# A change to a kernel

A Trainium2 kernel in Tile. Each change is traced through the code before it is run; then its result is given, and at the end why.

## The inputs

From the reference program:

~~~python
D_MODEL = 1024
BATCH = 1
SEQ = 256
DEPTH = 4
N_MIXERS = 3
EPS = 1e-6
D_FF = -(-8 * D_MODEL // (3 * 256)) * 256
FOURIER_GROUP = 128
N_FOURIER_GROUPS = D_MODEL // FOURIER_GROUP
S5_GROUP = 16
S5_GROUPS = D_MODEL // S5_GROUP
S5_STATE = 64
S5_DT_MIN = 1e-3
S5_DT_MAX = 1e-1
HEAD_DIM = 64
HEADS_PER_GROUP = D_MODEL // HEAD_DIM
DILATED_GROUPS = ((128, 1), (512, 4), (2048, 16))
N_ATTN_GROUPS = len(DILATED_GROUPS)
N_ATTN_HEADS = N_ATTN_GROUPS * HEADS_PER_GROUP
QKV_WIDTH = N_ATTN_GROUPS * 3 * HEADS_PER_GROUP * HEAD_DIM
ATTN_OUT = HEADS_PER_GROUP * HEAD_DIM
NUM_BUCKETS = 32
MAX_DISTANCE = 1024
N_LAYERS_A = (DEPTH + 2) // 3
N_LAYERS_B = (DEPTH + 1) // 3
N_LAYERS_C = DEPTH // 3
DEPTH_2 = 2
SSD_HEADS = 16
SSD_HEAD_DIM = 64
D_SSD = SSD_HEADS * SSD_HEAD_DIM
SSD_GROUPS = 2
SSD_STATE = 128
SSD_CONV = 4
SSD_CHUNK = 256
CONV_DIM = D_SSD + 2 * SSD_GROUPS * SSD_STATE
ATT_HEADS = 8
ATT_HEAD_DIM = 128
D_ATT = ATT_HEADS * ATT_HEAD_DIM
IDX_HEADS = 8
def setup_inputs(seed=0):
    out = dict(first_inputs(seed))
    for name, value in second_inputs(seed + 1).items():
        if name != "x":
            out[name + "_2"] = value
    return out
def setup_inputs(seed=0):
    import zlib
    import numpy as np
    out = dict(_drawn_inputs(seed))
    spreads = {}
    factors = {'s5_lambda_re': 34.821,
     'attn_q_gain': 4.033,
     'attn_k_gain': 4.183,
     'norm_ffn1_2': 5.644,
     'norm_mix_2': 2.824,
     'conv_b_2': 11.276,
     'ssd_norm_2': 19.682,
     'norm_ffn2_2': 7.997,
     'final_norm_2': 8.055,
     'd_skip_2': 8.0}
    for name, (base, spread) in spreads.items():
        noise = np.random.default_rng([zlib.crc32(name.encode()), seed]).standard_normal(out[name].shape)
        drawn = base * np.exp(spread * noise) if base else spread * noise
        out[name] = jnp.asarray(drawn.astype(out[name].dtype))
    for name, factor in factors.items():
        out[name] = (out[name] * factor).astype(out[name].dtype)
    return out
~~~

## The kernel

This version passes the check below. Parts that the changes do not touch are left out, as marked.

~~~python
import math
from contextlib import ExitStack
import numpy as np
import concourse.bass as bass
import concourse.tile as tile
from concourse import mybir
from concourse._compat import with_exitstack
F32 = mybir.dt.float32
F32R = mybir.dt.float32r
I32 = mybir.dt.int32
AF = mybir.ActivationFunctionType
OP = mybir.AluOpType
AX = mybir.AxisListType
P = 128
T = 256
D = 1024
NT = T // P
KC = D // P
FF = 2816
EPS = 1e-6
SLAB = 1024
RATE = 2.6
TOPK = 3
HEADS = 2
DSA = 1
STEPS = 6
XN = 4
RAWB = 4
SPB = 4
# ... lines 30 to 36 stand in the diff
CT = 4
CU = 2
QT = 5
IK = 3
OB = 0
OS = 2
OR = 6
QD = 7
AE = 4
ISM = 1000
EA = 11
UNITS = (None, 0, 1, 2, None, 3)
ATTN_OUT = ((0, 0), (0, 1), (0, 2), (1, 0), (1, 1), (0, 3), (1, 2), (1, 3))
MIX_ORDER = tuple("qi bc x0 z0 x1 z1 q0 k0 v0 q1 k1 v1".split())
MIX_OUT = tuple(c for g in (0, 4, 2, 6) for k in (g, g + 1) for c in (2 * k, 2 * k + 1))
class Task:
    def __init__(self, fn, delay):
        self.fn, self.left, self.done = fn, delay, False
    def cancel(self):
        self.fn = lambda: None
class Sched:
    def __init__(self):
        self.tasks = []
    def defer(self, fn, delay):
        t = Task(fn, delay)
        self.tasks.append(t)
        return t
    def pace(self, fns, every, wait=0):
        return [self.defer(f, wait + every * (i + 1)) for i, f in enumerate(fns)]
    def pipeline(self, n, stages, every, wait=0):
        def step(s):
            def f():
                for fn, lag in sorted(stages, key=lambda x: -x[1]):
                    if 0 <= s - lag < n:
                        fn(s - lag)
            return f
        return self.pace([step(s) for s in range(n + stages[-1][1])], every, wait)
    def join(self, n, fn, delay):
        left = [n]
        def arrive():
            left[0] -= 1
            if left[0] == 0:
                self.defer(fn, delay)
        return arrive
    def _run(self, t):
        self.tasks.remove(t)
        t.fn()
        t.done = True
    def tick(self):
        for t in list(self.tasks):
            t.left -= 1
        for t in sorted(self.tasks, key=lambda t: t.left):
            if t.left <= 0 and not t.done:
                self._run(t)
    def _next(self):
        return min(self.tasks, key=lambda t: t.left)
    def require(self, task):
        while not task.done:
            self._run(self._next())
    def require_in(self, tasks, k):
        while k in tasks and tasks[k] is None:
            self._run(self._next())
        if k in tasks:
            self.require(tasks[k])
    def flush(self):
        while self.tasks:
            self._run(self._next())
class Weights:
    def __init__(self, nc, pool, raw_bufs, split_bufs, ahead):
        self.nc, self.pool = nc, pool
        self.raw_bufs, self.split_bufs, self.ahead = raw_bufs, split_bufs, ahead
        self.specs, self.raw, self.ready = [], {}, {}
        self.n_dma = self.n_split = self.n_used = 0
        self.on_split = None
    def add(self, ap):
        self.specs.append(ap)
    def _dma(self):
        i = self.n_dma
        ap = self.specs[i]
        w = ap.shape[1]
# ... lines 117 to 120 left out
    def _split(self):
# ... lines 122 to 124 left out
        r = self.raw.pop(i)
# ... lines 126 to 128 left out
        self.nc.scalar.activation(hi[:, :w], r, AF.Copy)
# ... lines 130 to 145 left out
    def take(self):
# ... lines 147 to 151 left out
        return self.ready.pop(i)
# ... lines 153 to 156 left out
def tile_two_blocks(ctx: ExitStack, tc: tile.TileContext, A, out, upto=None, taps=None):
# ... lines 158 to 162 left out
    small = ctx.enter_context(tc.tile_pool(name="small", bufs=4))
# ... lines 164 to 169 left out
    def big(dt, name):
        return arena.tile([P, 2048], dt, tag="A", name=name)
    def tmp(dt=F32, name="tmp", n=512):
        return temps.tile([P, n], dt, tag="B", name=name, bufs=BB) if n == 512 else \
            temps.tile([P, n], dt, tag=f"B{n}", name=name, bufs=4)
    def acc():
        return accp.tile([P, 512], F32, tag="acc", name="acc")
    def aux():
        return auxp.tile([P, 512], F32, tag="aux", name="aux")
# ... lines 179 to 240 left out
    def product(ps, lhs, rhs, start, stop):
        nc.tensor.matmul(ps, lhs.hi, rhs.hi, start=start, stop=False, skip_group_check=True)
        nc.tensor.matmul(ps, lhs.hi, rhs.lo, start=False, stop=False, skip_group_check=True)
        nc.tensor.matmul(ps, lhs.lo, rhs.hi, start=False, stop=stop, skip_group_check=True)
# ... lines 245 to 260 left out
    class Normed:
# ... lines 262 to 277 left out
        def squares(self, h):
            for t in range(NT):
                j = tmp(name="sq")
# ... lines 281 to 294 left out
        def transposes(self, h):
            if self.hi is None:
                self.hi, self.lo = big(F32R, "xhi"), big(F32R, "xlo")
            for kk in range(2):
                ps = aux()
# ... lines 300 to 305 left out
                for u in range(2):
                    kc = h * 4 + kk * 2 + u
                    s = slice(kc * T, (kc + 1) * T)
                    parts.append((self.hi[:, s], self.lo[:, s], ps[:, u * T:(u + 1) * T],
                                  gains[:, self.col * KC + kc:self.col * KC + kc + 1]))
                for hi, _, p, g in parts:
                    nc.scalar.activation(hi, p, AF.Copy, scale=g)
                for hi, lo, p, g in parts:
                    nc.vector.scalar_tensor_tensor(lo, p, g, hi.bitcast(F32), OP.mult, OP.subtract)
        def chunk(self, kc, t):
            S.require(self.tasks[kc // 4])
            s = slice(kc * T + t * P, kc * T + (t + 1) * P)
            return Pair(self.hi[:, s], self.lo[:, s])
        def chunk_by_parity(self, kc, t):
            S.require(self.tasks[kc // 4])
            s = slice(kc * T + 1 - t, (kc + 1) * T, 2)
            return Pair(self.hi[:, s], self.lo[:, s])
    def slab_step(pss, src, k0, slab, first, last):
        hi, lo = slab
        order = [(kk, t) for kk in range(2) for t in range(NT)]
        for i, (kk, t) in enumerate(sorted(order, key=lambda v: v[1]) if last else order):
            rhs = Pair(hi[:, kk * 512:(kk + 1) * 512], lo[:, kk * 512:(kk + 1) * 512])
            product(pss[t], src(k0 + kk, t), rhs, first and kk == 0, last and kk == 1)
            if i % 2 == 1:
                S.tick()
    def in_proj(xn, nblk, evict, src=None, after_head=None, bank=lambda b: acc()):
        head = {}
        for b, s in order_in(nblk):
            if b not in head:
                head[b] = [bank(b) for _ in range(NT)]
            slab_step(head[b], src(b) if src else xn.chunk, 2 * s, W.take(), s == 0, s == 3)
            if s == 3:
                evict(b, head.pop(b))
                if b == 1 and after_head is not None:
                    after_head()
    def out_proj(src, nk, scale, xn, order=None):
        n, ps = nk // 2, {}
        for h, s in order or [(h, s) for h in range(2) for s in range(n)]:
            if s == 0:
                ps[h] = [acc() for _ in range(NT)]
            slab_step(ps[h], src, 2 * s, W.take(), s == 0, s == n - 1)
# ... lines 347 to 351 left out
    class Chunks:
        def __init__(self, n):
            self.tiles = [(big(F32R, "yhi"), big(F32R, "ylo")) for _ in range(-(-n // 8))]
            self.tasks = {}
        def parts(self, k, n=1):
            hi, lo = self.tiles[k // 8]
            s = slice(k % 8 * T, (k % 8 + n) * T)
            return Pair(hi[:, s], lo[:, s])
        def put(self, k, n, ps):
            p = self.parts(k, n)
            nc.scalar.activation(p.hi, ps, AF.Copy)
            nc.vector.tensor_tensor(p.lo, ps, p.hi.bitcast(F32), OP.subtract)
        def __call__(self, k, t):
            S.require_in(self.tasks, k)
            hi, lo = self.tiles[k // 8]
            s = slice(k % 8 * T + t * P, k % 8 * T + (t + 1) * P)
            return Pair(hi[:, s], lo[:, s])
    def ffn(xn, scale, nxt):
        hT = Chunks(22)
        waiting = []
        def trans(blocks):
            pts = []
            for b, hb in blocks:
                pt = aux()
# ... lines 376 to 382 left out
        def evict(b, ps):
            hb = tmp(name="hb")
            for t in range(NT):
                s = tmp(name="silu", n=256)
# ... lines 387 to 391 left out
            if b % 2 == 1 or b == 10:
# ... lines 393 to 395 left out
                for c, _ in blocks:
# ... lines 397 to 399 left out
    def fourier(xn, nxt):
# ... lines 401 to 407 left out
        for q in range(4):
            pss = [(aux if q == 2 else acc)() for _ in range(NT)]
# ... lines 410 to 414 left out
            for t in range(NT):
                if q == 0:
                    ys[t] = Pair(big(F32R, "yfhi"), big(F32R, "yflo"))
                hi, lo = ys[t].hi[:, q * 512:(q + 1) * 512], ys[t].lo[:, q * 512:(q + 1) * 512]
                r = xn.rstd[:, t:t + 1]
                nc.scalar.activation(hi, pss[t], AF.Copy, scale=r)
# ... lines 421 to 424 left out
        for q in range(4):
            ps = acc()
            for u in range(2):
                g = 2 * q + u
                for i, (t, c) in enumerate(((t, c) for t in range(NT) for c in range(2))):
                    s = slice(g * 256 + c * P, g * 256 + (c + 1) * P)
                    m = slice((t * 2 + c) * 256, (t * 2 + c + 1) * 256)
# ... lines 432 to 438 left out
    def bias_vectors():
        rb = tmp(name="rb")
        nc.gpsimd.dma_start(rb[:33, :48], A["rel_bias"])
        vec = dram.tile([16, 1024], F32, name="vec")
        oh = [tmp(name="hot") for _ in range(2)]
        for j in range(2):
            nc.gpsimd.dma_start(oh[j][:33], A["bucket_hot"][:, j * 512:(j + 1) * 512])
        def sums(j):
            ps = aux()
            if j == 0:
                nc.tensor.matmul(ps[:16], rb[:33, :16], oh[0][:33], start=True, stop=True)
            else:
                for g in (1, 2):
                    c = slice((g - 1) * 256, g * 256)
                    nc.tensor.matmul(ps[:16, c], rb[:33, 16 * g:16 * g + 16], oh[1][:33, c],
                                     start=True, stop=True)
            row = tmp(name="row")
# ... lines 456 to 461 left out
        return bass.AP(tensor=v.tensor, offset=ap[:, 255:256].offset,
                       ap=[v.ap[0]] + [[-s, n] for s, n in v.ap[1:]])
    def attention(xn, nxt):
# ... lines 465 to 473 left out
        def permuted_rstd():
            ps = aux()
            for t in range(NT):
                for h in range(2):
                    nc.tensor.matmul(ps[64 * h:64 * h + 64, t:t + 1], ident[:, 1 - t::2], xn.rstd[:, h:h + 1],
                                     start=t == 0, stop=True, skip_group_check=True, tile_position=(0, 64 * h))
# ... lines 480 to 482 left out
        def qk_tile(u, g):
            if g == 0:
                qk[u, 0] = big(F32, "qk01")
            elif g == 2 and (u, 1) not in qk:
                qk[u, 1] = big(F32, "qk2")
            return qk[u, g // 2][:, g % 2 * 1024:(g % 2 + 1) * 1024]
        def v_tile(half, g):
            if g == 0:
                vt[half] = big(F32, "v01")
            elif g == 2 and (2 * half, 1) not in qk:
                qk[2 * half, 1] = big(F32, "qk2")
            t = vt[half][:, g * 1024:(g + 1) * 1024] if g < 2 else qk[2 * half, 1][:, 1024:2048]
            return t.rearrange("p (t c) -> p t c", t=NT)
        def evict(b, ps):
            half, u, g = unit_block(b)
            if u is None:
# ... lines 499 to 501 left out
                for t in range(NT):
                    r = xn.rstd[:, t:t + 1] if g == 0 else rk[:, t:t + 1]
                    nc.scalar.activation(v[:, t], ps[t], AF.Copy, scale=r)
# ... lines 505 to 508 left out
            js, qn = [tmp(name="qsq") for _ in range(NT)], []
# ... lines 510 to 530 left out
            dst = qk_tile(u, g)
            def trans():
                for w in range(2):
                    pt = aux()
# ... lines 535 to 538 left out
                    for j in range(2):
                        o = dst[:, w * 512 + j * T:w * 512 + (j + 1) * T]
# ... lines 541 to 547 left out
                        nc.scalar.activation(o, i, AF.Copy, scale=gq[:, w * 3 + g:w * 3 + g + 1])
# ... lines 549 to 551 left out
        def load_bias(j):
            bias[j] = big(F32, "bias")
# ... lines 554 to 558 left out
        def scores(u, hp, t):
            if t == 1 and hp == 0:
                load_bias(u * 2 + 1)
            pss = [aux(), aux()]
# ... lines 563 to 566 left out
            for g, kt, n in order:
                for e in range(2):
                    m = qk[u, g // 2][64 * e:64 * e + 64, g % 2 * 1024:(g % 2 + 1) * 1024]
                    at = 512 + hp * T + kt * P * (n == 128)
                    nc.tensor.matmul(pss[e][:, col:col + n], m[:, hp * T + t * P:hp * T + (t + 1) * P],
                                     m[:, at:at + n], start=True, stop=True)
                col += n
            state[u, hp, t] = pss, [tmp(name="sc") for _ in range(2)], \
                [small.tile([P, 4], F32, tag="st", name="st", bufs=10) for _ in range(2)]
# ... lines 576 to 579 left out
        def exps(u, hp, t):
            for _, s, st in zip(*state[u, hp, t]):
                nc.scalar.activation(s, s, AF.Exp, scale=-1.0, bias=st[:, 0:1], accum_out=st[:, 2:3])
        def divide(u, hp, t):
            for _, s, st in zip(*state[u, hp, t]):
                nc.vector.reciprocal(st[:, 3:4], st[:, 2:3])
            for _, s, st in zip(*state[u, hp, t]):
                nc.gpsimd.tensor_scalar(s, s, st[:, 3:4], None, OP.mult)
        def probs(u, hp, t):
            pts = []
            for s in state[u, hp, t][1]:
                pt = aux()
# ... lines 592 to 595 left out
        def evict_probs(u, hp, t):
            pTs = []
            for pt in state[u, hp, t]:
                pTs.append(tmp(name="pT"))
                nc.scalar.activation(pTs[-1], pt, AF.Copy)
            state[u, hp, t] = pTs
        def values(u, hp, t):
# ... lines 603 to 605 left out
            po = aux()
            for j, (g, kt) in enumerate(keys):
                for e, pT in enumerate(state[u, hp, t]):
                    c = u % 2 * 256 + (2 * hp + e) * 64
                    nc.tensor.matmul(po[64 * e:64 * e + 64, :P], v_tile_of(u // 2, g)[:, kt, c:c + 64],
                                     pT[:, j * P:(j + 1) * P], start=j == 0, stop=j == 3,
                                     skip_group_check=True, tile_position=(0, 64 * e))
            state[u, hp, t] = po
        def put(u, hp, t):
            p, po = oT.parts(2 * u + hp), state.pop((u, hp, t))[:, :P]
            nc.scalar.activation(backwards(p.hi)[:, t], po, AF.Copy)
# ... lines 617 to 635 left out
        def src(b):
# ... lines 637 to 640 left out
        in_proj(xn, 18, evict, src)
# ... lines 642 to 684 left out
    def transposed(src, widths=128):
        ps = aux()
        for j, v in enumerate(src):
            nc.tensor.transpose(ps[:, j * P:(j + 1) * P], v, ident)
        return ps
    def mixer(xn, nxt, li):
        yT = Chunks(16)
        rows = small.tile([P, 48], F32, tag="rows", name="rows", bufs=2)
        nc.gpsimd.dma_start(rows, bass.AP(tensor=A["ssd_rows"].tensor, offset=A["ssd_rows"].offset + li * 48,
# ... lines 694 to 696 left out
        V = {}
# ... lines 698 to 704 left out
        def small_block():
            hi, lo = W.take()
            ps = aux()
            for kc in range(KC):
                S.require(xn.tasks[kc // 4])
                s = slice(kc * 88, (kc + 1) * 88)
# ... lines 711 to 713 left out
            raw = tmp(name="smallT", n=256)
            nc.vector.tensor_copy(raw[:88], ps[:88, :T])
            def natural():
                pt = aux()
# ... lines 718 to 720 left out
            def index_key(pt):
                n = small.tile([P, NT, 88], F32, tag="nat", name="nat", bufs=2)
                kk = tmp(name="kidx", n=256)
# ... lines 724 to 736 left out
        def index_keys():
            ps = transposed([V["kk"][:, t * P:(t + 1) * P] for t in range(NT)])
            kT = tmp(name="kiT", n=256)
            nc.scalar.activation(kT, ps[:, :T], AF.Copy)
# ... lines 741 to 743 left out
        def index_queries(ps):
            q = []
            for t in range(NT):
                v = tmp(name="qi")
                nc.scalar.activation(v, ps[t], AF.Copy, scale=xn.rstd[:, t:t + 1])
                rope(v.rearrange("p (h e) -> p h e", h=8), t, 16, 8)
                q.append(v)
            V["qiT"] = big(F32, "qiT")
            def trans():
                for j in range(2):
                    pt = transposed([q[t][:, (2 * j + u) * P:(2 * j + u + 1) * P]
                                     for u in range(2) for t in range(NT)])
                    nc.scalar.activation(V["qiT"][:, j * 512:(j + 1) * 512], pt, AF.Copy)
            S.defer(trans, 3)
        def index_scores(t, h0):
            n = (t + 1) * P
            per = 512 // n
            if h0 == 0:
                V["sc", t] = tmp(name="iscore", n=256)
            sc = V["sc", t]
            wi = V["wi"]
            banks = [aux(), aux()]
# ... lines 766 to 771 left out
            rs = [tmp(name="relu") for _ in range(2)]
# ... lines 773 to 798 left out
        def key_masks():
            for t in range(NT):
                n = (t + 1) * P
                sc = V.pop(("sc", t))
# ... lines 803 to 807 left out
        def conv_block(b, ps):
            nat = []
            for t in range(NT):
                v = tmp(name="xbc")
                nc.scalar.activation(v, ps[t], AF.Copy, scale=xn.rstd[:, t:t + 1])
                nat.append(v)
            def trans(j):
                pt = transposed([nat[t][:, (2 * j + u) * P:(2 * j + u + 1) * P]
                                 for u in range(2) for t in range(NT)])
                i = tmp(name="xbcT")
                nc.scalar.activation(i, pt, AF.Copy)
                c = tmp(name="conv")
# ... lines 820 to 832 left out
            def gated(j, c):
# ... lines 834 to 836 left out
                else:
                    if j == 0:
                        V["bc"] = big(F32, "bc")
# ... lines 840 to 844 left out
        def x_natural(ch, c):
            if "x" not in V:
                V["x"] = big(F32, "xnat")
            pt = transposed([c[:, u * T + t * P:u * T + (t + 1) * P] for t in range(NT) for u in range(2)])
            nc.scalar.activation(V["x"].rearrange("p (t c) -> p t c", t=NT)[:, :, ch * P:(ch + 2) * P],
                                 pt.rearrange("p (t c) -> p t c", t=NT), AF.Copy)
            if ch % 4 == 2:
                heads_ready()
        def gate(b, ps):
            if "z" not in V:
                V["z"] = big(F32, "z")
# ... lines 856 to 860 left out
        def steps():
# ... lines 862 to 864 left out
            def decay():
                nc.vector.tensor_tensor(v, d, rows[:, None, :16].to_broadcast([P, NT, 16]), OP.add)
                nc.vector.scalar_tensor_tensor(e, v, -1.0, v, OP.mult, OP.min)
                nc.scalar.activation(e, e, AF.Exp)
                nc.scalar.activation(ea, rows[:, 16:32], AF.Exp)
# ... lines 870 to 886 left out
            def sums():
                V["cs_ps"] = ps = aux()
# ... lines 889 to 892 left out
            def keep():
                V["cs"] = small.tile([P, 32], F32, tag="cs", name="cs", bufs=2)
                nc.vector.tensor_copy(V["cs"], V.pop("cs_ps")[:, :32])
            def turn():
                V["cs_ps"] = ps = aux()
                for t in range(NT):
                    nc.tensor.transpose(ps[:16, t * P:(t + 1) * P], V["cs"][:, t * 16:(t + 1) * 16], ident)
            def spread():
                r = tmp(name="csT", n=256)
                nc.vector.tensor_copy(r[:16], V.pop("cs_ps")[:16, :T])
                dr = dram.tile([16, T], F32, name="cs_d", tag="cs_d", bufs=2)
                nc.gpsimd.dma_start(dr, r[:16])
                for g in range(2):
                    V["csb", g] = big(F32, "csb")
# ... lines 907 to 909 left out
            for fn, at in ((decay, 2), (ratio, 4), (lambda: series((15, 13, 11, 9)), 6), (softplus, 8), (sums, 12),
                           (keep, 14), (turn, 16), (spread, 18)):
                S.defer(fn, STEPS + at)
        def similar():
            bc = V["bc"]
            banks = [aux() for _ in range(2)]
# ... lines 916 to 930 left out
        def heads(g):
            e, po = {}, {}
            keys = ((slice(0, T), slice(0, T)), (slice(T, T + P), slice(P, T)))
            def fade(h):
                csb = V["csb", h // 8][:, h % 8 * T:(h % 8 + 1) * T]
                e[h] = tmp(name="seg")
# ... lines 937 to 940 left out
            def weigh(h):
                for k, (o, _) in enumerate(keys):
                    nc.vector.scalar_tensor_tensor(e[h][:, o], e[h][:, o], V["dt"][:, k, h:h + 1],
                                                   V["cb", h // 8][:, o], OP.mult, OP.mult)
            def mix(h):
                m = e.pop(h)
                po[h] = ps = aux()
# ... lines 948 to 951 left out
            def collect(h):
                y, v = (V[n].rearrange("p (t c) -> p t c", t=NT)[:, :, h * 64:(h + 1) * 64] for n in ("y", "x"))
                nc.vector.scalar_tensor_tensor(y, v, rows[:, 32 + h:33 + h],
                                               po.pop(h)[:, :128].rearrange("p (t c) -> p t c", t=NT),
                                               OP.mult, OP.add)
            if "y" not in V:
                V["y"] = big(F32, "y")
# ... lines 959 to 964 left out
        def normalize(g):
            s = slice(g * 512, (g + 1) * 512)
# ... lines 967 to 972 left out
            def squares():
                for t in range(NT):
                    j = tmp(name="ysq")
# ... lines 976 to 980 left out
            def apply():
                for t in range(NT):
                    y = V["y"][:, t * D + g * 512:t * D + (g + 1) * 512]
                    nc.scalar.activation(y, y, AF.Copy, scale=st["r"][:, t:t + 1])
# ... lines 985 to 989 left out
        def ssd_chunks(j):
            pt = transposed([V["y"][:, t * D + (2 * j + u) * P:t * D + (2 * j + u + 1) * P]
                             for u in range(2) for t in range(NT)])
            for u in range(2):
# ... lines 994 to 997 left out
                nc.scalar.activation(p.hi, i, AF.Copy, scale=g)
                nc.vector.scalar_tensor_tensor(p.lo, i, g, p.hi.bitcast(F32), OP.mult, OP.subtract)
        def qk_block(u, w, ps):
            nat = []
            for t in range(NT):
                v = tmp(name="qnat")
                nc.scalar.activation(v, ps[t], AF.Copy, scale=xn.rstd[:, t:t + 1])
                rope(v.rearrange("p (h e) -> p h e", h=4), t, 0, 16)
                nat.append(v)
            if w == 0:
                V["qk", u] = big(F32, "dqk")
            dst = V["qk", u][:, w * 1024:(w + 1) * 1024]
            def trans():
                for j in range(2):
                    pt = transposed([nat[t][:, (2 * j + k) * P:(2 * j + k + 1) * P]
                                     for k in range(2) for t in range(NT)])
                    nc.scalar.activation(dst[:, j * 512:(j + 1) * 512], pt, AF.Copy)
            return S.defer(trans, QT)
        def v_block(u, ps):
            if u == 0:
                V["v"] = big(F32, "dv")
            for t in range(NT):
                nc.scalar.activation(V["v"][:, u * 1024 + t * 512:u * 1024 + (t + 1) * 512], ps[t], AF.Copy,
# ... lines 1021 to 1023 left out
            cols = ((0, slice(0, P)), (1, slice(P, 3 * P)))
            def scores(h):
                sc[h] = ps, s, st = aux(), tmp(name="dsc"), small.tile([P, 8], F32, tag="dst", name="dst", bufs=6)
# ... lines 1027 to 1045 left out
            def probs(h):
                s = sc.pop(h)[1]
                po[h] = transposed([s[:, j * P:(j + 1) * P] for j in range(3)])
            def evict_probs(h):
                pt, po[h] = po[h], tmp(name="dpT")
                nc.scalar.activation(po[h][:, :384], pt[:, :384], AF.Copy)
            def values(h):
                pT = po[h]
                po[h] = ps = aux()
# ... lines 1055 to 1058 left out
            def put(h):
                yT.put(8 + u * 4 + h, 1, po.pop(h)[:, :T])
# ... lines 1061 to 1079 left out
    class S5:
        def __init__(self):
            self.jobs = []
            self.credit = 0
            self.last = None
# ... lines 1085 to 1091 left out
            self.wb, self.ct = {}, {}
            self.plan()
        def run(self, n):
            self.credit += n
            while self.jobs and self.credit > 0:
                f, cost = self.jobs.pop(0)
                f()
                self.credit -= cost
        def plan(self):
# ... lines 1101 to 1103 left out
            def load():
                R["p"] = big(F32, "s5p")
# ... lines 1106 to 1108 left out
            def load_bc():
                R["b"], self.c = big(F32, "s5b"), big(F32, "s5c")
# ... lines 1111 to 1115 left out
            def sm(name):
                k = {"q": "zr", "n": "zi", "t2": "t"}.get(name, name)
                at = 1408 + 64 * slots.setdefault(k, len(slots))
                R[name] = R["p"][:, at:at + 64]
# ... lines 1120 to 1157 left out
            def tables():
                p = R["pk"]
                self.pbc = big(F32, "s5pbc")
# ... lines 1161 to 1163 left out
                for r in range(2):
                    nc.scalar.activation(pb[:64, r], p[:64, r, :, 7::-1], AF.Copy)
                    nc.scalar.activation(pb[64:, r], p[64:, r, :, 0:8], AF.Copy)
                    nc.scalar.activation(pc[:64, r], p[:64, r, :, 1:9], AF.Copy)
                    nc.scalar.activation(pc[64:, r], p[64:, r, :, 8:0:-1], AF.Copy)
# ... lines 1169 to 1192 left out
            def bbar(h):
                def f():
                    if h == 0:
                        self.bb = big(F32, "s5bb")
                    s = slice(32 * h, 32 * h + 32)
# ... lines 1198 to 1200 left out
                    cmul([o[:, r, s] for r in range(2)], [b[:, r, s] for r in range(2)], f_,
                         tmp(name="s5t").rearrange("p (g k) -> p g k", k=16))
# ... lines 1203 to 1206 left out
            job(lambda: nc.scalar.activation(c()[:, 1], c()[:, 1], AF.Copy, scale=-1.0), 0)
            def sums(side, part):
                def f():
                    if "sum" not in R:
                        R["sum"] = big(F32, "s5sum")
                    x, y = (self.c, R["pc"]) if side == "c" else (self.bb, R["pb"])
                    if part == 0:
# ... lines 1214 to 1219 left out
            def product_jobs(side, m):
                s = slice(4 * m, 4 * m + 4)
# ... lines 1222 to 1224 left out
                def first():
                    y = R["pc"] if side == "c" else R["pb"]
                    st["t"] = tmp(name="s5pr")
# ... lines 1228 to 1246 left out
            def set_c(m):
                def begin():
                    if m == 0:
                        cur["s"] = big(F32, "s5set")
                    elif m >= 2:
                        S.require(done[m - 2])
                def store():
                    g.dma_start(self.ct_d[m // 2][:, (m % 2) * 1024:(m % 2 + 1) * 1024], half_of(m))
                    done[m] = self.last = S.defer(lambda: self.taps(m, half_of(m)), 3)
# ... lines 1256 to 1258 left out
            def set_b(i, m):
                def begin():
                    if i == 0:
                        S.require(done[15])
                        cur["wbo"] = big(F32, "s5wb")
                    elif i >= 2:
                        S.require(turned[i - 2])
                def turn():
                    k, half = m // 2, slice(m % 2 * 1024, (m % 2 + 1) * 1024)
                    if k == KEEP[0] and m % 2 == 0:
                        self.wb[k] = cur["wbo"]
                    elif k in KEEP and m % 2 == 0:
                        self.wb[k] = big(F32, "wb")
                    o = self.wb.get(k, cur["wbo"])[:, half]
                    b = parts_of(m)
                    for h in range(2):
                        ps = transposed([b[:, 2 * h + u, r] for u in range(2) for r in range(2)])
                        nc.scalar.activation(o[:, h * 512:(h + 1) * 512], ps, AF.Copy)
                    if k not in KEEP:
                        g.dma_start(self.wb_d[k][:, half], o)
                def turn_later():
                    turned[i] = self.last = S.defer(turn, 3)
# ... lines 1281 to 1292 left out
        def load_wb(self, k):
            self.wb[k] = big(F32, "wb")
            nc.sync.dma_start(self.wb[k], self.wb_d[k])
        def load_ct(self, k, tile=None):
            self.ct[k] = big(F32, "ct") if tile is None else tile
            nc.sync.dma_start(self.ct[k], self.ct_d[k])
        def taps(self, m, ct):
            fwd, bwd = aux(), aux()
            c = self.c.rearrange("p (r g k) -> p r g k", r=2, g=64)
            bb = self.bb.rearrange("p (r g k) -> p r g k", r=2, g=64)
            ct = ct.rearrange("p (q r k) -> p q r k", q=4, r=2)
            def step(ps, at, r, q, lo, hi, rhs):
                g = 4 * m + q
                n = 16 if q == 3 else 32
                lhs = bb[:, r, g:g + n // 16].rearrange("p g k -> p (g k)")
                nc.tensor.matmul(ps[32 * q:32 * q + n, at:at + rhs.shape[1]], lhs[lo:hi], rhs,
                                 start=r == 0 and at == 0, stop=r == 1, skip_group_check=True,
                                 tile_position=(lo, 32 * q))
# ... lines 1311 to 1313 left out
            for r in range(2):
                for q in range(4):
                    step(bwd, 0, r, q, 64, 128, ct[64:, q, r, 16:])
                    step(fwd, 16, r, q, 0, 64, ct[:64, q, r, :112])
            nc.tensor.matmul(fwd[:112, :16], ident[:, :112], self.skip[:, m * 16:(m + 1) * 16],
                             start=False, stop=True, skip_group_check=True)
            if m % 2 == 0:
                self.kt = tmp(name="taps")
            o = self.kt[:112, m % 2 * 240:(m % 2 + 1) * 240]
            nc.scalar.activation(o[:, :112], bwd[:112, :112], AF.Copy)
            nc.scalar.activation(o[:, 112:], fwd[:112, :P], AF.Copy)
# ... lines 1325 to 1330 left out
            kd = self.kd.rearrange("m (q k) x -> k (m q) x", q=4)
            nc.sync.dma_start(self.local_d[i][16 * j:16 * j + 16].rearrange("k (g x) -> k g x", g=16),
                              kd[:16, 16 * i:16 * i + 16, (7 - j) * 16:(7 - j) * 16 + 128])
        def load_local(self, i):
            t = big(F32, "local")
            nc.sync.dma_start(t, self.local_d[i])
            return t
        def first_half(self, xn):
            def begin():
                self.run(1000)
                self.U = big(F32, "U")
            fs = [f for both in zip(*[self.turn_in(xn, 0, e) for e in range(2)]) for f in both]
            def end():
                self.gather(0)
                for k in (3, 4, 5):
                    self.load_wb(k)
            self.early = S.pace([begin] + fs + [end], 1, EA)[-1]
        def turn_in(self, xn, h, e):
            st = {}
            k2 = 2 * h + e
            def flip():
                st["pt"] = transposed([x[:, t, (2 * k2 + u) * P:(2 * k2 + u + 1) * P]
                                       for u in range(2) for t in range(NT)])
            def gain():
                st["h"], st["q"] = tmp(name="hT"), tmp(name="hq")
                for u in range(2):
                    kc = 2 * k2 + u
                    gcol = gains[:, xn.col * KC + kc:xn.col * KC + kc + 1]
                    nc.scalar.activation(st["h"][:, u * T:(u + 1) * T].rearrange("p (j c) -> p j c", j=8),
                                         st["pt"][:, u * T:(u + 1) * T].rearrange("p (c j) -> p j c", j=8),
                                         AF.Copy, scale=gcol)
            def blocks():
                for u in range(2):
                    s = slice(u * T, (u + 1) * T)
                    nc.vector.transpose(st["q"][:, s].rearrange("p (s j k) -> p j s k", s=2, j=8), st["h"][:, s])
            def spread():
                if e == 0:
                    self.banks = [(acc if h else aux)() for _ in range(4)]
                for m in range(4):
                    for q in range(4):
                        nc.tensor.transpose(self.banks[q][:, (4 * e + m) * 32:(4 * e + m + 1) * 32],
                                            st["q"][32 * q:32 * q + 32, m * P:(m + 1) * P],
                                            ident[32 * q:32 * q + 32, 32 * q:32 * q + 32])
            return flip, gain, blocks, spread
        def gather(self, h):
            for q in range(4):
                o = self.U.rearrange("p (q h x) -> p q h x", q=4, h=2)[:, q, h]
                if h == 0:
                    nc.scalar.activation(o, self.banks[q][:, :256], AF.Copy)
                else:
                    by_m = lambda v: v.rearrange("p (m c) -> p m c", c=32)
                    nc.vector.tensor_tensor(by_m(o), by_m(self.banks[q][:, :256]),
                                            self.rows[:, None, :].to_broadcast([P, 8, 32]), OP.mult)
        def mix(self, xn, nxt):
            self.run(1000)
            S.require(self.last)
            S.require(self.early)
            second = [self.turn_in(xn, 1, e) for e in range(2)]
            for k in range(2):
                for f in second:
                    f[k]()
            r = xn.rstd
            pick = small.tile([P, 32], F32, tag="s5pick", name="s5pick", bufs=1)
            for t in range(NT):
                nc.vector.tensor_scalar(pick[:, t * 16:(t + 1) * 16], self.sel[:, 128:144], r[:, t:t + 1], None, OP.mult)
            ps = acc()
            nc.tensor.matmul(ps[:, :32], self.sel[:, :P], pick, start=True, stop=True)
            self.rows = small.tile([P, 32], F32, tag="s5rows", name="s5rows", bufs=1)
            nc.vector.tensor_copy(self.rows, ps[:, :32])
            U = self.U
            for q in range(4):
                o = U[:, q * 512:q * 512 + 256].rearrange("p (m c) -> p m c", c=32)
                nc.vector.tensor_tensor(o, o, self.rows[:, None, :].to_broadcast([P, 8, 32]), OP.mult)
            for f in second:
                f[2]()
            for _ in range(2):
                W.split_ahead()
            for k in range(8):
                if k not in self.wb:
                    self.load_wb(k)
# ... lines 1411 to 1498 stand in the diff
            for i, f in enumerate(first):
                f()
                if i >= ISC and i % ISM:
# ... lines 1502 to 1509 stand in the diff
                if i >= OB and i % OS == 0:
                    next(between, lambda: None)()
            for f in between:
# ... lines 1513 to 1520 stand in the diff
            rest = S.defer(rest, OR)
            for k in range(4, 8):
                oT.tasks[k] = rest
            def evict(b, ps):
                for t in range(NT):
                    sg = tmp(name="sg", n=256)
                    nc.scalar.activation(sg, ps[t][:, 256:], AF.Sigmoid)
                    nc.vector.tensor_tensor(sg, ps[t][:, :256], sg, OP.mult)
                    xv = x[:, t, b * 256:(b + 1) * 256]
                    nc.vector.tensor_tensor(xv, xv, sg, OP.add)
                if b % 2 == 1:
                    nxt.half_ready(b // 2)
            in_proj(xn, 4, evict, src=lambda b: oT, bank=lambda b: (aux if b == 1 else acc)())
        def outputs(self, b, ps, oT):
            yT, gl = tmp(name="y"), tmp(name="gelu")
            def gelu():
                for u in range(2):
                    nc.scalar.activation(gl[:, u * T:(u + 1) * T].rearrange("p (c j) -> p j c", j=8),
                                         yT[:, u * T:(u + 1) * T].rearrange("p (j c) -> p j c", j=8),
                                         AF.Gelu_apprx_tanh)
            return lambda: nc.vector.transpose(yT, ps), gelu, lambda: oT.put(2 * b, 2, gl)
    kinds = [k for k, _ in layers]
    shared = {}
    def rope_setup():
        shared["rope"] = rope_tables()
        shared["tri"] = consts.tile([P, T], F32, name="tri")
        nc.gpsimd.dma_start(shared["tri"], A["tri"])
        shared["causal"] = consts.tile([P, P], F32, name="causal")
        nc.gpsimd.dma_start(shared["causal"], A["causal"])
    bias_task = S.defer(bias_vectors, 200) if "attention" in kinds else None
    rope_task = S.defer(rope_setup, 120) if "mix" in kinds else None
    norms = []
    for kind, i in layers:
        norms.append(Normed(i + {"ffn": 4, "ffn1": 8, "mix": 10, "ffn2": 12}.get(kind, 0)))
    s5 = S5() if any(k == "s5" for k, _ in layers) else None
    for n, (kind, i) in enumerate(layers):
        if kind == "s5":
            norms[n].only_scale = True
            norms[n].on_half = lambda h, xn=norms[n]: h == 0 and s5.first_half(xn)
            if n:
                s5.run(1)
                S.defer(lambda: setattr(W, "on_split", lambda: s5.run(RATE)), 6)
            else:
                s5.run(1000)
                S.require(s5.last)
    for h in range(2):
        norms[0].half_ready(h)
    if kinds[0] == "fourier":
        norms[0].squares(0)
        norms[0].squared[0].cancel()
        S.require(norms[0].tasks[0])
    last = Normed(0)
    last.only_scale = True
    final = {}
    def final_gain():
        final["g"] = big(F32, "gf")[:, :D]
        nc.sync.dma_start(final["g"], bass.AP(tensor=A["final_norm"].tensor, offset=A["final_norm"].offset,
                                              ap=[[0, P], [1, D]]))
        final["y"] = big(F32, "yout").rearrange("p (t d) -> p t d", t=NT)
    def times_gain(h):
        if h == 0:
            final_gain()
            for t in range(NT):
                nc.vector.tensor_tensor(final["y"][:, t, :512], x[:, t, :512], final["g"][:, :512], OP.mult)
    last.on_half = times_gain
    norms.append(last)
    for n, (kind, i) in enumerate(layers):
        nxt = norms[n + 1]
        if kind == "fourier":
            fourier(norms[n], nxt)
        elif kind == "attention":
            attention(norms[n], nxt)
        elif kind == "s5":
            W.on_split = None
            s5.mix(norms[n], nxt)
        elif kind == "mix":
            mixer(norms[n], nxt, i)
        else:
            ffn(norms[n], 1.0 if kind == "ffn" else 0.5, nxt)
        if taps is not None and (kind, i) in taps:
            nc.sync.dma_start(taps[kind, i].rearrange("(t p) d -> p t d", p=P), x)
    S.flush()
    r = last.rstd
    for t in range(NT):
        for h, eng in enumerate((nc.scalar, nc.sync)):
            c = slice(h * 512, (h + 1) * 512)
            o = final["y"][:, t, c]
            if h == 0:
                nc.scalar.activation(o, o, AF.Copy, scale=r[:, t:t + 1])
# ... lines 1610 to 1737 left out
~~~

## The check

Each version is built for the chip and then run in the instruction-level simulator with its race detector on. The run must end, and the outputs must be finite and agree with the reference within bounds. A version can fail by a data race, a semaphore race, a deadlock, NaN or inf, wrong values, a read of memory that it has not written, or a refusal by the build. The simulator fills memory that was never written with NaN and refuses most reads of bytes that still belong to an earlier tile. Tile gives a tile its slot at its first write; tiles of one tag take their slots in the order in which the code first writes them, while other ready work may be reordered; a deadlock over slots is found when the kernel is built. The race detector takes semaphore waits and drains, with what follows from them, as order. Queue order serves between TensorE's matmuls and transposes, except in the row-tile case below; on another engine it does not order a compute instruction's write after an earlier compute instruction's read, whatever the distance. It also counts as data races, when nothing orders them, two engines on one PSUM bank and 32-partition quadrant, reads included; two matmuls from different row tiles of one tiling mode into one bank and quadrant; and two Pool instructions in which different Q7 cores both read or both write the same 16 partitions, the cores being counted from each operand's start partition. A wait on an engine's compute instruction covers its earlier compute instructions. Most reads of SBUF or PSUM bytes last written under another tensor's name are refused, padding included.

## Change 1, to the kernel above

~~~diff
--- before.py
+++ after.py
@@ -30,7 +30,7 @@
 BB = 12
 AR = 13
 GD = 3
-ISC = 45
+ISC = 30
 DS = (0, 1, 2, 3, 4, 4, 5, 5)
 IP = 5
 TW = 14
@@ -1411,88 +1411,73 @@
             def u_of(m, q):
                 return U[:, q * 512 + m * 32:q * 512 + (m + 1) * 32]
             es = [big(F32, "es") for _ in range(2)]
+            for e in es:
+                nc.gpsimd.memset(e[:, :64], 0.0)
             ends = {}
             def chunk_ends(k):
-                ps = aux()
+                ends[k] = ps = aux()
                 for u in range(2):
-                    for q in range(4):
-                        m = 2 * k + u
-                        nc.tensor.matmul(ps[32 * q:32 * q + 32, u * 256:(u + 1) * 256], u_of(m, q),
-                                         self.wb[k][:, u * 1024 + q * 256:u * 1024 + (q + 1) * 256],
-                                         start=u == 0, stop=True, skip_group_check=True, tile_position=(0, 32 * q))
-                ends[k] = tmp(name="ends")
-                nc.scalar.activation(ends[k], ps, AF.Copy)
+                    for r in range(2):
+                        for q in range(4):
+                            for d in range(2):
+                                at = u * 1024 + q * 256 + r * P + 64 * d
+                                o = (r * 8 + u * 4 + q) * 32
+                                nc.tensor.matmul(ps[64 * d:64 * d + 64, o:o + 32], self.wb[k][:, at:at + 64],
+                                                 u_of(2 * k + u, q)[:, ::1 - 2 * d], start=True, stop=True,
+                                                 skip_group_check=True, tile_position=(0, 64 * d))
             def place(k):
-                e = ends.pop(k)
-                ps = transposed([e[:, u * 256 + r * P:u * 256 + (r + 1) * P] for r in range(2) for u in range(2)])
-                src = ps.rearrange("p (r g c) -> p r g c", r=2, g=8)
-                dst = es[k // 4].rearrange("p (c r g) -> p r g c", r=2, g=32)[:, :, k % 4 * 8:k % 4 * 8 + 8]
-                if k < 4:
-                    nc.vector.tensor_copy(dst[:64], src[:64])
+                src = ends.pop(k).rearrange("p (r g c) -> p r g c", r=2, g=8)[:, :, :, :31]
+                dst = es[k // 4].rearrange("p (c r g) -> p r g c", r=2, g=32)[:, :, k % 4 * 8:k % 4 * 8 + 8, 1:]
+                if k in (2, 3):
+                    nc.vector.tensor_copy(dst, src)
                 else:
-                    nc.scalar.activation(dst[:64], src[:64], AF.Copy)
-                nc.scalar.activation(dst[64:], src[64:, :, :, ::-1], AF.Copy)
+                    nc.scalar.activation(dst, src, AF.Copy)
             for k in range(2):
                 chunk_ends(k)
-            for k in range(2, 4):
-                place(k - 2)
-                chunk_ends(k)
-            for k in range(2, 4):
                 place(k)
             for f in second:
                 f[3]()
             self.gather(1)
-            for k in range(4, 8):
+            for k in range(2, 8):
                 chunk_ends(k)
-                if k >= 5:
-                    place(k - 1)
-            place(7)
-            H = [big(F32, "H") for _ in range(2)]
-            for r in range(2):
-                h = H[r].rearrange("p (g c) -> p g c", g=64)
-                nc.gpsimd.memset(h[:64, :, 0:1], 0.0)
-                nc.gpsimd.memset(h[64:, :, 31:32], 0.0)
+                place(k)
             def scan_ops(w):
                 a8 = self.a8[:, :, 32 * w:32 * w + 32].rearrange("p (k r) g -> p k r g", k=2)
                 t = small.tile([P, 2, 2, 32], F32, tag=f"s5t{w}", name="s5t", bufs=1)
                 swapped = bass.AP(tensor=t.tensor, offset=t[:, 1, 1:2].offset, ap=[t.ap[0], [-32, 2], [1, 32]])
                 e = es[w].rearrange("p (c r g) -> p c r g", r=2, g=32)
-                for c in range(1, 31):
+                for c in range(2, 32):
                     yield lambda: nc.vector.tensor_tensor(t, a8, e[:, c - 1, None].to_broadcast([P, 2, 2, 32]), OP.mult)
                     yield lambda: nc.vector.tensor_tensor(e[:, c], e[:, c], t[:, 0], OP.add)
-                    def last():
-                        nc.vector.tensor_tensor(e[:, c], e[:, c], swapped, OP.add)
-                        if c in (11, 23, 30):
-                            states(w, c - 11 if c < 30 else 24, c + 1)
-                    yield last
-            def states(w, c0, c1):
-                src = es[w].rearrange("p (c r g) -> p r g c", r=2, g=32)
-                gs = slice(32 * w, 32 * w + 32)
-                for r in range(2):
-                    h = H[r].rearrange("p (g c) -> p g c", g=64)
-                    nc.scalar.activation(h[:64, gs, c0 + 1:c1 + 1], src[:64, r, :, c0:c1], AF.Copy)
-                    nc.scalar.activation(h[64:, gs, 31 - c1:31 - c0], src[64:, r, :, c0:c1][:, :, ::-1], AF.Copy)
+                    yield lambda: nc.vector.tensor_tensor(e[:, c], e[:, c], swapped, OP.add)
             ybank = [acc() for _ in range(4)]
-            def part(k, i, local=None):
+            def outputs_of(k, s, q):
+                return ybank[k // 2][32 * q:32 * q + 32, k % 2 * 256:(k % 2 + 1) * 256].rearrange(
+                    "p (j s k) -> p j s k", j=8, s=2)[:, :, s]
+            def within(k, local):
                 for s in range(2):
                     m = 2 * k + s
                     for q in range(4):
-                        o = ybank[k // 2][32 * q:32 * q + 32, k % 2 * 256:(k % 2 + 1) * 256].rearrange(
-                            "p (j s k) -> p j s k", j=8, s=2)[:, :, s]
-                        g = 4 * m + q
-                        if i == 0:
-                            lhs, rhs = u_of(m, q), local[:, m % 4 * 512 + q * P:m % 4 * 512 + (q + 1) * P]
-                        else:
-                            lhs = H[i - 1][:, g * 32:(g + 1) * 32]
-                            at = s * 1024 + q * 256 + (i - 1) * P
-                            rhs = self.ct[k][:, at:at + P]
-                        nc.tensor.matmul(o, lhs, rhs, start=i == 0 and s == 0 and k % 2 == 0, stop=i == 2,
+                        nc.tensor.matmul(outputs_of(k, s, q), u_of(m, q),
+                                         local[:, m % 4 * 512 + q * P:m % 4 * 512 + (q + 1) * P],
+                                         start=s == 0 and k % 2 == 0, stop=False,
                                          skip_group_check=True, tile_position=(0, 32 * q))
+            def entering(k):
+                h = es[k // 4].rearrange("p (c r g) -> p r g c", r=2, g=32)
+                for d in range(2):
+                    rows = slice(64 * d, 64 * d + 64)
+                    for r in range(2):
+                        for s in range(2):
+                            for q in range(4):
+                                at = s * 1024 + q * 256 + r * P
+                                nc.tensor.matmul(outputs_of(k, s, q), h[rows, r, k % 4 * 8 + 4 * s + q, ::1 - 2 * d],
+                                                 self.ct[k][rows, at:at + P], start=False, stop=d == 1 and r == 1,
+                                                 skip_group_check=True, tile_position=(64 * d, 32 * q))
             local = [self.load_local(i) for i in range(4)]
             for k in range(4):
                 self.load_ct(k)
             for k in range(8):
-                part(k, 0, local[k // 2])
+                within(k, local[k // 2])
             for k in range(4, 8):
                 self.load_ct(k, local[k - 4])
             first, second = scan_ops(0), scan_ops(1)
@@ -1502,8 +1487,7 @@
                     next(second)()
             oT = Chunks(8)
             for k in range(4):
-                for i in (1, 2):
-                    part(k, i)
+                entering(k)
             between = iter([f for b in range(2) for f in self.outputs(b, ybank[b], oT)])
             for i, f in enumerate(second):
                 f()
@@ -1513,8 +1497,7 @@
                 f()
             def rest():
                 for k in range(4, 8):
-                    for i in (1, 2):
-                        part(k, i)
+                    entering(k)
                 fs = [self.outputs(b, ybank[b], oT) for b in (2, 3)]
                 for f in [f for both in zip(*fs) for f in both]:
                     f()
~~~

### Trace

1. The diff by hunk.
 - `ISC` goes from 45 to 30, so the second scan's interleaving starts earlier.
 - Each `es` tile (tag A) gets a Pool memset of columns 0:64.
 - `chunk_ends` swaps its operands: weights are stationary, `u_of` moves, and the output goes to an aux bank in two 64-partition halves.
 - `place` reads that bank directly, without tmp `ends` or the transposes, and writes `es` from column group 1 on.
 - The placing loops are reordered.
 - Both `H` tiles, their memsets and `states` are gone; the scan runs over c = 2..31.
 - `part` splits into `within` (start flag, full contraction) and `entering` (64-row contractions, `tile_position=(64 * d, 32 * q)`).
 - The last two hunks call `entering(k)` in place of `part(k, 1)` and `part(k, 2)`.

2. `chunk_ends` by numbers.
 - For k=0, u=0, r=0, q=0, d=0: at=0, o=0, stationary `wb[0][:, 0:64]` (128 rows, 64 columns), moving 128 x 32, output ps[0:64, 0:32].
 - For d=1: at=64, output ps[64:128, 0:32], moving columns reversed.
 - Last trip u=1, r=1, q=3, d=1: at = 1024+768+128+64 = 1984, so the slice ends at 2048; o = 15*32 = 480, ending at 512. Everything stays within one bank.
 - Could repeated `start=True` destroy sums? Every region is finished by one matmul, and `first_mm` clears only bits, not data, by the Trainium skill's PSUM page.
 - The contraction is the full 128 rows for both d. Only the column tile differs, so no two row tiles meet here.

3. Does the swapped product keep the old values? The old code formed u.T @ wb and transposed it, so row p of part r was column r*128+p. The new output row 64d+p' comes from column r*128+64d+p', which is the same value. The old upper half was reversed in c on placing; now the moving operand is reversed before the product. Both put chunk 31-c at position c, so the values agree.

4. `place`. The source view (r g c) has g = u*4+q, matching o = (r*8+u*4+q)*32. It keeps c = 0..30 and writes groups 1..31. For k=7 the g range is 24:32. Source and destination are each [128, 2, 8, 31]. VectorE handles k = 2 and 3, ScalarE the others, and both may read PSUM. Group 0 is written by `nc.gpsimd.memset(e[:, :64], 0.0)`, so every one of the 2048 columns of `es` has a writer under its own name. `ends.pop(k)` follows its own `chunk_ends(k)` directly in both loops, leaving at most the current bank in use.

5. The scan. Old e[c] for c = 1..30 is new e[c+1] for c+1 = 2..31. The first trip multiplies e[:, 1] into e[:, 2]; the last multiplies e[:, 30] into e[:, 31]. Do the lambdas bind c late? Each is called before the generator is advanced again, so c is current. There are 30*3 = 90 operations per scan. With `ISC` = 30 the first loop can advance the second scan at most 60 times, so `next(second)()` cannot run out. The order among VectorE operations on `t` and `e` is made by Tile's dependency waits, since all touch named tiles.

6. The states used by `entering`. Old `H` lower half held old e[c-1] at c, which is new e[c], with zero at 0. Old upper half held at j the value old e[30-j] = new e[31-j], with zero at j=31. Reading `::1` for d=0 and `::-1` for d=1 gives exactly these. The group index k%4*8+4s+q matches g = 4(2k+s)+q less 32(k//4). For k=7, s=1, q=3 it is 31. Numerically the two 64-row halves summed equal the old 128-row product.

7. Start bits in `ybank`. `within(0)` with s=0 sets start once per quadrant of bank 0; s=1 finds clear bits and overwrites, and k=1 takes columns 256:512 likewise. `entering` has `start=False` throughout, so it accumulates. The flags are consistent.

8. Concurrency in `entering`. For k=0, d=0, r=0, s=0, q=0, the operands are rows 0:64, the output is `ybank[0][0:32]`, and the position is (0, 0). For d=1 with the same r, s, q, the rows are 64:128, the output is the same partitions and the very same columns, and the position is (64, 0). Both have K=64 and M=32, so this is one tiling mode with two row tiles writing one bank and quadrant. Does anything order them? The last d=0 matmul is r=1, s=1, q=3 at (0, 96); the next is d=1, r=0, s=0, q=0 at (64, 0). Between them stands no other engine's work on that bank, no drain and no wait. Operands `h` and `self.ct[k]` are ready before d=0 starts, so d=1 needs no fresh wait.

9. Would Tile supply the wait? Two TensorE writes into a bank get queue order only, which is not enough across row tiles. The Trainium skill's PSUM page says different row tiles may not access one bank at once, that software must synchronise them, and that such writes raise the collision error. The check likewise excepts row tiles from queue order. Compare `taps`: rows 64:128 go to `bwd` and rows 0:64 to `fwd`, separate banks. Here both directions share `ybank[k // 2]`.

10. Does it recur? Going from k=0 to k=1 in the same bank, d=1 of k=0 is followed by d=0 of k=1, again the other row tile. `rest` repeats the pattern for k = 4..7. Every call carries the conflict, on every schedule.

11. Forecast. The layout, indices, zero column, flags and scan range all close, so wrong values or unwritten reads are not expected from the algebra. The unsynchronised row tiles (0, 32q) and (64, 32q) writing one bank and quadrant are certain and should be reported as a PSUM data race at the first `entering(0)`.

Verdict before the run: it fails with a data race (chance of passing: 4 in 100).

### Result

The version was refused by the build.

~~~text
AssertionError: matmul: the stationary operand (lhsT) lowers to [[2048, 64], [-64, 32]], whose free dimension has a negative step; the compiler back end reads the stationary operand back to front, so lhsT cannot be reversed (the compiler back end: "RHS AP cannot have negative stride")
  line 1718, in kernel: tile_two_blocks(tc, aps, out)
  line 1578, in tile_two_blocks: s5.mix(norms[n], nxt)
  line 1490, in mix: entering(k)
  line 1473, in entering: nc.tensor.matmul(outputs_of(k, s, q), h[rows, r, k % 4 * 8 + 4 * s + q, ::1 - 2 * d],
~~~

## Trying a fix

The build refuses the stationary operand in `entering`. At k=0, d=1, r=0, s=0, q=0, `h[rows, r, ..., ::1 - 2 * d]` takes 64 rows of a 2048-column `es` tile and walks 32 groups of 64 columns backwards: [[2048, 64], [-64, 32]]. The change's `::1 - 2 * d` on that operand set it off; in `chunk_ends` the reversed operand moves, which is allowed. Reversing `self.ct[k]` would permute output columns, not output partitions, so the upper states themselves must be turned after the scan, which needs them in scan order. Swapping them inside `es` through a tmp keeps `H` away. Then both halves contract in one 128-row matmul at (0, 32 * q), which also removes the row-tile conflict of steps 8 to 10 that this refusal hid.

~~~diff
--- before.py
+++ after.py
@@ -1465,13 +1465,19 @@
             def entering(k):
                 h = es[k // 4].rearrange("p (c r g) -> p r g c", r=2, g=32)
-                for d in range(2):
-                    rows = slice(64 * d, 64 * d + 64)
-                    for r in range(2):
-                        for s in range(2):
-                            for q in range(4):
-                                at = s * 1024 + q * 256 + r * P
-                                nc.tensor.matmul(outputs_of(k, s, q), h[rows, r, k % 4 * 8 + 4 * s + q, ::1 - 2 * d],
-                                                 self.ct[k][rows, at:at + P], start=False, stop=d == 1 and r == 1,
-                                                 skip_group_check=True, tile_position=(64 * d, 32 * q))
+                for r in range(2):
+                    for s in range(2):
+                        for q in range(4):
+                            at = s * 1024 + q * 256 + r * P
+                            nc.tensor.matmul(outputs_of(k, s, q), h[:, r, k % 4 * 8 + 4 * s + q, :],
+                                             self.ct[k][:, at:at + P], start=False, stop=r == 1,
+                                             skip_group_check=True, tile_position=(0, 32 * q))
+            def turn_upper(w):
+                e = es[w].rearrange("p (c x) -> p c x", c=32)
+                for c0 in (0, 8):
+                    v = tmp(name="swap").rearrange("p (c x) -> p c x", c=8)
+                    near, far = e[64:, c0:c0 + 8], e[64:, 24 - c0:32 - c0]
+                    nc.scalar.activation(v[64:], near, AF.Copy)
+                    nc.scalar.activation(near, far[:, ::-1], AF.Copy)
+                    nc.scalar.activation(far, v[64:, ::-1], AF.Copy)
             local = [self.load_local(i) for i in range(4)]
             for k in range(4):
@@ -1487,4 +1493,5 @@
                     next(second)()
             oT = Chunks(8)
+            turn_upper(0)
             for k in range(4):
                 entering(k)
@@ -1496,4 +1503,5 @@
             for f in between:
                 f()
+            turn_upper(1)
             def rest():
                 for k in range(4, 8):
~~~

The stationary operand becomes [[2048, 128], [64, 32]], and all `ybank` writers use row tile 0, so refusal and collision both go. Groups c0..c0+7 trade with 24-c0..31-c0, for c0 = 0 and 8, so upper position j holds group 31-j, the zero group landing at 31. Each turn adds two tmp tiles of `BB` = 12, used briefly, and no tag A tile. Risks are slot order, since the `es` memsets come earlier, and left-out lines. Chance of passing: 82 in 100.

The patched version passed the check.

The run confirms that the patch cures the refusal and that the row-tile conflict is gone with it; it was not run on a chip, and neither cure was tested alone. The swap adds six ScalarE copies per `es` tile, all after that tile's scan; change 1 had already removed the copying of finished groups during the scan. "must be turned after the scan" is too strong: the removed `states(w, c - 11 if c < 30 else 24, c + 1)` turned them piecewise during it.

## Why change 1 failed

The deciding rule comes from the build's message: the stationary operand of a matmul may not have a negative free step. The moving operand may be reversed, as the accepted `chunk_ends` shows. Before the change, `states` did the reversal in ScalarE copies into `H`, and `part` passed `H[i - 1][:, g * 32:(g + 1) * 32]` forwards as the stationary operand. Those 128-row matmuls at `(0, 32 * q)` also kept to one row tile.

On a chip. The build refuses this version, so no program exists and nothing reaches a chip.

The trace in hindsight. Step 6 is right about the values but stopped short. It took "Reading `::1` for d=0 and `::-1` for d=1 gives exactly these" as settled once the values agreed, and did not ask whether a reversed pattern is allowed as the stationary operand. Step 8 looked at the same operands for rows, outputs, tile positions and order, but not for the sign of their steps. A separate legality check of each operand's role was called for.

The row tile conflict of steps 8 to 10 follows from the code and the PSUM rule, but the build stopped first, so no run showed it. Step 11 named it as the failure to be reported, although a refusal at build precedes any race. The patched version removes both faults, the second by contracting all 128 rows in each matmul of `entering`.

To carry over. When a matmul operand is sliced with a negative step, as when a change moves a reversal from a copy into a matmul, lower the stationary operand by hand to step and count and check the sign of its free step, separately from the moving operand. Rank anything the build refuses ahead of a race.
